# A change to a kernel

A Trainium2 kernel in raw Bass. Each change is traced through the code before it is run; then its result is given, and at the end why.

## The inputs

From the reference program:

~~~python
D_MODEL = 1024
BATCH = 1
SEQ = 512
DEPTH = 1
GRID_W = 64
N_MEM = 256
HEAD_DIM = 64
NA_HEADS = 6
NA_WIDTH = NA_HEADS * HEAD_DIM
NA_WIN_ROWS = 8
NA_WIN_COLS = 16
RW_HEADS = 6
RW_WIDTH = RW_HEADS * HEAD_DIM
DECAY_LORA = 64
AAA_LORA = 64
GATE_LORA = 128
MEM_HEADS = 4
MEM_WIDTH = MEM_HEADS * HEAD_DIM
N_BRANCH = 3
N_EXPERTS = 16
EC_CAPACITY = 2
EXPERT_FF = 2 * D_MODEL
RMS_EPS = 1e-6
GN_EPS = 64e-5
IN_WIDTHS = (NA_WIDTH, NA_WIDTH, NA_WIDTH, RW_WIDTH, RW_WIDTH, RW_WIDTH, DECAY_LORA, AAA_LORA, GATE_LORA, MEM_WIDTH, D_MODEL, D_MODEL, D_MODEL)
D_IN = sum(IN_WIDTHS)
CHUNK = 64
MIX_A_WIDTH = D_MODEL // 2
MIX_B_WIDTH = D_MODEL - MIX_A_WIDTH
A_GROUPS = 8
A_GROUP_DIM = MIX_A_WIDTH // A_GROUPS
A_BLOCK = 128
B_HEADS = 8
B_HEAD_DIM = MIX_B_WIDTH // B_HEADS
B_LEFT_CHUNKS = 8
B_BAND = (B_LEFT_CHUNKS + 1) * CHUNK
REL_CLIP = 128
PEER_HEADS = 8
PEER_NKEYS = 128
PEER_EXPERTS = PEER_NKEYS * PEER_NKEYS
PEER_QDIM = 256
PEER_HALF = PEER_QDIM // 2
EPS = 1e-6
def setup_inputs(seed=0):
    out = dict(first_inputs(seed))
    for name, value in second_inputs(seed + 1).items():
        if name != "x":
            out[name + "_2"] = value
    return out
def setup_inputs(seed=0):
    import zlib
    import numpy as np
    out = dict(_drawn_inputs(seed))
    spreads = {}
    factors = {'norm_mix_g': 3.11,
     'norm_mem_g': 8.0,
     'na_rpb': 5.493,
     'rw_mu_w': 7.635,
     'rw_w2': 2.843,
     'rw_a0': 3.193,
     'rw_k_k': 27.675,
     'rw_k_a': 4.714,
     'rw_ln_g': 23.326,
     'rw_ln_b': 18.137,
     'norm_ffn_g': 3.375,
     'ln_mix_g_2': 3.97,
     'gmlp_norm_g_2': 20.282,
     'q_norm_g_2': 8.0,
     'k_norm_g_2': 8.0,
     'rel_bias_2': 24.149,
     'ln_ffn_g_2': 64.0,
     'gmlp_b_s_2': 3.545}
    for name, (base, spread) in spreads.items():
        noise = np.random.default_rng([zlib.crc32(name.encode()), seed]).standard_normal(out[name].shape)
        drawn = base * np.exp(spread * noise) if base else spread * noise
        out[name] = jnp.asarray(drawn.astype(out[name].dtype))
    for name, factor in factors.items():
        out[name] = (out[name] * factor).astype(out[name].dtype)
    return out
~~~

## The kernel

This version passes the check below. Parts that the changes do not touch are left out, as marked.

~~~python
import itertools
import math
# ... lines 3 to 9 stand in the diff
    0, 128, 256, 512, 896, 960, 992, 1280, 1792, 1920, 2432, 2560, 2688, 2696)
(K_MIX, K_MEM, K_FFN, K_MIX2, K_FFN2, K_MU, K_MUWA, K_W0, K_A0, K_KK, K_KA, K_RK, K_LNG, K_LNB, K_QN, K_KN, K_END) = (
    0, 8, 16, 24, 32, 40, 58, 60, 66, 72, 75, 78, 81, 84, 87, 88, 89)
BASE = 16512
# ... lines 14 to 19 stand in the diff
class Counts:
    def __init__(self):
        self.point, self.total, self.strict = {}, {}, False
    def set(self, name, sem, n):
        if not self.strict:
            assert self.point.get(name, (sem,))[0] is sem, name
            self.point[name] = (sem, n)
class Engine:
    def __init__(self, e, counts, sem):
        self.e, self.c, self.sems, self.seen = e, counts, sem, {}
        self.sem, self.n, self.link = None, 0, None
    def signals(self, name):
        self.sem, self.n = self.sems[name], 0
    def wait_ge(self, *names):
        for name in names:
            if name in self.c.point:
                self.at_least(*self.c.point[name])
            else:
                assert not self.c.strict, name
    def at_least(self, sem, n):
        if self.seen.get(id(sem), 0) < n:
            self.e.wait_ge(sem, n)
            self.seen[id(sem)] = n
    def own(self):
        if self.n:
            self.at_least(self.sem, self.n if self.link is None else self.link)
    def done(self, inst, name=None):
        inst.then_inc(self.sem, 1)
# ... lines 48 to 50 left out
    def mark(self, name):
        self.c.set(name, self.sem, self.n)
    def dma(self, out, in_, sem, name):
        s = self.sems[sem]
# ... lines 55 to 64 stand in the diff
        i = self.e.matmul(out, l, r, start=st, stop=sp, skip_group_check=True)
        if name is not None:
            self.done(i, name)
    def tr(self, out, in_, ident, name=None):
        i = self.e.transpose(out, in_, ident[0:in_.shape[0], 0:in_.shape[0]])
        if name is not None:
            self.done(i, name)
    def split(self, out, pairs, name, st=True, sp=True):
# ... lines 73 to 77 left out
class Lanes(Engine):
    def tt(self, o, a, b, op, name=None, free=False):
        free or self.own()
        self.done(self.e.tensor_tensor(o, a, b, op), name)
    def ts(self, o, a, s1, op, s2=None, op2=None, name=None, free=False):
        free or self.own()
        if op2 is None:
            self.done(self.e.tensor_scalar(o, a, s1, None, op), name)
        else:
            self.done(self.e.tensor_scalar(o, a, s1, s2, op, op2), name)
    def stt(self, o, a, sc, b, o0, o1, name=None, free=False):
        free or self.own()
        self.done(self.e.scalar_tensor_tensor(out=o, in0=a, scalar=sc, in1=b, op0=o0, op1=o1), name)
    def cp(self, o, a, name=None, free=False):
        free or self.own()
        self.done(self.e.tensor_copy(o, a), name)
# ... lines 94 to 102 left out
    def ttr(self, o, a, b, scale, start, o0, o1, acc, name=None, free=False):
        free or self.own()
        self.done(self.e.tensor_tensor_reduce(out=o, in0=a, in1=b, scale=scale, scalar=start, op0=o0, op1=o1, accum_out=acc), name)
# ... lines 106 to 118 left out
    def act(self, o, a, f, name=None, **k):
        self.own()
        self.done(self.e.activation(o, a, f, **k), name)
# ... lines 122 to 124 left out
    def next(self, tag="", skip=0):
        self.n += skip
        n, k = self.n, len(self.ids)
        self.n += 1
        before = [(self.name, n - k)] if n >= k else list(self.first)
        return self.ids[n % k], (self.name, n), before
def bc(ap, n):
    return ap.to_broadcast(list(ap.shape[:-1]) + [n])
def pair(ap):
    return ap.rearrange("p (a b) -> p a b", a=2)
# ... lines 135 to 141 stand in the diff
        names = "abcd"[:len(shape)]
        return a.rearrange("p (" + " ".join(names) + ") -> p " + " ".join(names), **dict(zip(names, shape)))
    def A(name, off, *shape, dt=F32):
        assert D0 + off + int(np.prod(shape)) <= O_TAIL, (name, off, shape)
        return T(name, D0 + off, *shape, dt=dt)
    def L(name, off, *shape, dt=F32):
        return T(name, O_TAIL + off, *shape, dt=dt)
# ... lines 149 to 154 stand in the diff
    small = T("small", O_SMALL, 192)
    ring = [T(f"ring{i}", O_RING + 2048 * (NS - 1 - i), 2048) for i in range(NS)]
    X = T("x", O_X, 4, 1024)
# ... lines 158 to 211 left out
        dv.tt(lo, w, hi.bitcast(F32), SUB, name=("wlo", n))
# ... lines 213 to 215 left out
    def pe_start(pe):
        pe.signals("pe_in")
        for i2 in range(2):
            for c in range(8):
                pe.wait_ge("ident", ("xn_a", 2 * i2), ("xn_a", 2 * i2 + 1))
# ... lines 221 to 294 left out
    def po_start(po):
        po.signals("pool_rw")
        po.fill(small[:, 8:9], 1.0, name="one_a")
        po.wait_ge(("hlo", 7), ("tr_h", 7))
# ... lines 299 to 312 left out
        turn = Turn("fill", FB, [("evict_in", 10)])
# ... lines 314 to 329 left out
        for _ in range(MEM_LAG):
# ... lines 331 to 337 left out
        for half in range(2):
# ... lines 339 to 367 left out
        for _ in range(MEM_LAG - 2):
            yield
        turn = Turn("fill", FB)
        turn.n = 38
# ... lines 372 to 378 left out
    def ac_filler(ac):
        turn = Turn("fill", FB)
        free = [None, None]
        for m in range(35):
# ... lines 383 to 390 left out
            if free[q] is not None:
                ac.wait_ge(free[q])
# ... lines 393 to 396 left out
            if 6 <= m < 9:
# ... lines 398 to 403 left out
                if free[q] is not None:
                    ac.wait_ge(free[q])
# ... lines 406 to 415 left out
        ac.act(sc, sc, ACT.Sqrt, name="mem_std")
        for _ in range(MEM_LAG - 1):
# ... lines 418 to 425 left out
        for half in range(2):
# ... lines 427 to 463 left out
        before = iter(())
# ... lines 465 to 473 left out
        for _ in before:
# ... lines 475 to 488 left out
        b, use, before = turn.next()
# ... lines 490 to 506 left out
    def ac_prep(ac, turn, d):
        ac.signals(f"act_rw{d}")
        gone = 0
        def upto(n):
            nonlocal gone
            step, gone = n - gone, n
# ... lines 513 to 534 left out
        b, use, _ = turn.next()
# ... lines 536 to 541 left out
        ac.act(T5, T5, ACT.Exp, scale=-DECAY, name=("e0", d))
        ac.act(T3, T4, ACT.Exp, scale=DECAY, name=("e1", d))
        ac.act(T4, T4, ACT.Exp, scale=-DECAY, name=("e2", d))
# ... lines 545 to 547 left out
    def dv_prep(dv, turn, d):
# ... lines 549 to 552 left out
        def upto(n):
            nonlocal gone
            step, gone = n + 2 * d - gone, n + 2 * d
# ... lines 556 to 573 left out
        turn.next(skip=5)
# ... lines 575 to 578 left out
        dv.tt(T5, T4, T3, SUB, name=("e0_in", d))
# ... lines 580 to 586 left out
        dv.tt(K, K, P1, MUL, name=("k_new", d))
# ... lines 588 to 594 left out
        dv.tt(T2, T2, T1, MUL, name=("b_vec", d))
# ... lines 596 to 619 left out
    def po_prep(po, d):
        if d == 0:
            po.wait_ge(("evict_in", 10), ("proj", 10))
        else:
            po.wait_ge(("y_ps", 0, 7), ("state", 0, 7))
        po.fill(SS[0], 0.0, name=("zero_state", d))
# ... lines 626 to 638 left out
    def pe_matrix(pe, turn, d, j):
# ... lines 640 to 656 left out
        for n, src in enumerate((None, T2, K, VV)):
# ... lines 658 to 682 left out
        for n in range(1, 6):
# ... lines 684 to 691 left out
            for g in range(2):
                b, use, before = turn.next()
                pe.wait_ge(("x", d, j, n, g), ("tt", d, j, n - 1, g), *before)
                for i in range(3):
                    for q in range(2):
                        x, tt = X1[HALF[1 - q], 3 * g + i, :], TT[HALF[1 - q], 3 * g + i, :]
                        last = (i, q) == (2, 1)
# ... lines 699 to 702 left out
        b, use, before = turn.next()
# ... lines 704 to 721 left out
        b, use, before = turn.next()
# ... lines 723 to 758 left out
        b, use, _ = turn.next()
# ... lines 760 to 771 left out
        b, use, _ = turn.next()
# ... lines 773 to 789 left out
        for _ in range(4):
# ... lines 791 to 795 left out
        level(dv, BT[1], slice(0, 6), 1, M4, name=("masked", d, j, 1))
# ... lines 797 to 825 left out
    def pe_chunks(pe, turn, d, j):
        M4, ATok, At, U0 = bufs(j)
        for q in range(2):
# ... lines 829 to 832 left out
            for e in range(2):
                b, use, before = turn.next()
                pe.wait_ge(("at", d, j, q), ("state", d, n - 1) if n else ("zero_state", d), *before)
# ... lines 836 to 909 left out
        for _ in range(6):
# ... lines 911 to 937 left out
        turn = Turn("pb", PB, [("evict_in", 10), ("hlo", 7)])
# ... lines 939 to 944 left out
        turn = Turn("pb", PB)
# ... lines 946 to 951 left out
        turn = Turn("pb", PB)
# ... lines 953 to 960 left out
    def halve(dv, src, hi, lo, name=None):
        dv.cp(hi, src)
        dv.tt(lo, src, hi.bitcast(F32), SUB, name=name)
# ... lines 964 to 1019 left out
        ps, use, before = out_bank(("var",))
# ... lines 1021 to 1058 left out
        ps, use, _ = out_bank(("var",))
# ... lines 1060 to 1080 left out
        ac.act(N5, lg, ACT.Sigmoid, name="sig_g")
# ... lines 1082 to 1089 left out
        st, tt = mid_turns()
        between = pe_out(pe)
# ... lines 1092 to 1125 left out
        st, tt = mid_turns()
        between = dv_out(dv)
# ... lines 1128 to 1159 left out
        st, tt = mid_turns()
        between = ac_out(ac)
# ... lines 1162 to 1205 left out
    def ac_btile(ac, m, tile, taken, n0=0):
# ... lines 1207 to 1240 left out
        turn = Turn("out", list(range(8)), MID_END)
# ... lines 1242 to 1251 left out
        turn = Turn("wo", list(range(7)), [("out", 23)])
# ... lines 1253 to 1291 left out
        turn = Turn("out", list(range(8)))
# ... lines 1293 to 1315 left out
        turn = Turn("wo", list(range(7)))
# ... lines 1317 to 1337 left out
    def ac_norm(ac, i, junk, sq, col0=0, of=None):
# ... lines 1339 to 1342 left out
        ac.act(q, q, ACT.Sqrt, name=(sq, "std", i))
# ... lines 1344 to 1370 left out
    two, picks, from_first = A("two", 22688, 2, 128), A("picks", 22944, 32), A("from_first", 22976, 8)
# ... lines 1372 to 1397 left out
        return next(n for n in range(192) if n not in EXTRA and turn_of(n) == r)
# ... lines 1399 to 1416 left out
    def po_moe(po):
        po.signals("pool_moe")
        for i in range(4):
            po.wait_ge(("xn1", i))
            po.dma(h_dram.rearrange("(a p) f -> p a f", p=128)[:, i, :], XN1[:, i, :], f"h_stored{i // 2}", ("h_stored", i))
        for c in range(8):
            if c == 0:
                po.wait_ge("route_end", ("h_stored", 1), ("h_stored", 3))
            if c == 1:
                po.wait_ge(("moe", 3))
            if c >= 2:
                po.wait_ge(("x_ps", c - 2))
# ... lines 1429 to 1434 left out
        for _ in range(5):
# ... lines 1436 to 1440 left out
        for _ in range(3):
# ... lines 1442 to 1519 left out
        for n, src in enumerate((top, idxf)):
# ... lines 1521 to 1533 left out
        dv.cp(ii8, ti8, name="route_end")
# ... lines 1535 to 1570 left out
    def ac_moe(ac):
        ac.signals("act_moe")
        ac.wait_ge("logits")
        ac.act(lgt, lgt, ACT.Exp, name="exp_r")
        xt = Turn("moe_x", XBK)
        xt.next()
        b, use, _ = xt.next()
# ... lines 1578 to 1581 left out
        for c in range(8):
# ... lines 1583 to 1598 left out
            for n in range(2):
                ac.wait_ge(("down_ps", c))
                if c >= 2:
                    ac.wait_ge(("put_ps", c - 2, 3, 1))
# ... lines 1603 to 1609 stand in the diff
    gate_sq, gate_sp = M("gate_sq", 14336, 512), [M(f"gate_sp{i}", 14848 + 512 * i, 512) for i in range(2)]
    QT = [M("query0", 4096, 16, 256), M("query1", 23600, 16, 256)]
    sk = M("sub_keys", 8192, 16, 128)
    k2_, v2 = M("k_2", 10240, 4, 512), M("v_2", 12288, 4, 512)
    gT, aT = M("g_t", 14336, 8, 256), M("a_t", 16384, 8, 256)
    uv, fT = M("gate_uv", 18432, 2, 2, 512), M("f_t", 18432, 8, 256)
# ... lines 1616 to 1626 left out
    TILES = 22
    Q0, K0, V0, GV0, GU0, O0, P0 = 0, 2, 4, 6, 8, 10, 14
# ... lines 1629 to 1636 left out
    def sp_tile2(sp, s):
        if s < NS:
            sp.wait_ge(("moe", (186, 186, 191)[s]))
        elif s < 13:
            sp.wait_ge(("w2lo", s - NS))
        elif s < 15:
            sp.wait_ge(("used", 8))
        elif s < 17:
            sp.wait_ge(("used", 27 - s))
        else:
            sp.wait_ge(("used", s - 2))
        sem = f"early{s - 13}" if s in (13, 14) else f"ring{(s + 1) % NS if s < 13 else s % 2}"
        sp.dma(place2(s), I["wt2"][SEQ[s] if s < 10 else s % TILES], sem, ("tile2", s))
# ... lines 1650 to 1652 left out
    def sp_first(sp):
# ... lines 1654 to 1679 left out
        sp.dma(sk, I["skT"].rearrange("p (a b) -> p a b", a=16), "sub_keys", "sub_keys")
        sp_tile2(sp, 15)
# ... lines 1682 to 1687 stand in the diff
        for m in range(6):
            sp_tile2(sp, TILES + m)
# ... lines 1690 to 1695 left out
        for h in range(2, 8):
            sp_bias(sp, h)
            if h < 5:
# ... lines 1699 to 1704 stand in the diff
        yield from ((("q", j), 2 + j) for j in range(2))
        yield ("out", 5), 6
        yield from ((("k", j), 4 + j) for j in range(2))
# ... lines 1708 to 1710 left out
        yield from ((key, b) for key, b in ((("out", 6), 7), (("out", 7), 6), (("out", 8), 7), (("o", 0), 6), (("out", 9), 6), (("o", 1), 7),
                                            (("o", 2), 6), (("o", 3), 7), (("sp", 0), 6), (("sp", 1), 7)))
# ... lines 1713 to 1726 left out
    def pe_first(pe, few):
# ... lines 1728 to 1760 left out
        def rows_of_query(i):
            b, use, before = few.next()
            w = w8(place2(P0))
            pe.wait_ge(("tile2", P0), ("f_t", i, 0), ("f_t", i, 1), *before)
# ... lines 1765 to 1856 left out
        b, use, before = few.next()
        w = w8(place2(P0 + 1))
        pe.wait_ge(("tile2", P0 + 1), ("f_t", 1, 0), ("f_t", 1, 1), *before)
# ... lines 1860 to 1866 left out
    def ac_first(ac, few):
        ac.signals("act_mix2")
        sc = st8[:, 8:10]
        def out(s):
# ... lines 1871 to 1874 left out
            ac.wait_ge(("used", s), "n_inv")
# ... lines 1876 to 1879 left out
        def high(s):
            ac.wait_ge(("tile2", s), ("used", s - 2))
# ... lines 1882 to 1895 left out
        ac.act(W2S[1][0], w8(place2(1)), ACT.Copy, name=("w2hi", 1))
# ... lines 1897 to 1941 left out
        ac.act(sc, sc, ACT.Sqrt, name=("gv_std", 0))
# ... lines 1943 to 1951 left out
        ac.act(q, q, ACT.Sqrt, name=("x3", "std", 0))
# ... lines 1953 to 1959 left out
        def rows_of_query(i):
            b, use, _ = few.next()
            ac.wait_ge(("used", P0) if i else ("qrow_ps", 0))
# ... lines 1963 to 1971 left out
        def scores(h):
            b, use, _ = few.next()
            ac.wait_ge(("score_ps", 0, h))
# ... lines 1975 to 1981 left out
        for half in (1, 0):
# ... lines 1983 to 1987 left out
        ac.act(q, q, ACT.Sqrt, scale=1.0 / 1024, bias=EPS_C, name=("x3", "std", 1))
        ac.wait_ge(("x3", "inv", 1))
# ... lines 1990 to 1993 left out
        b, use, _ = few.next()
        ac.wait_ge(("used", P0 + 1))
# ... lines 1996 to 2000 left out
    def dv_first(dv, few):
# ... lines 2002 to 2028 left out
        def head_scale(x):
            dv.wait_ge(("qk_std", 0, x))
            dv.recip(hs, hs)
            for j in range(2):
                wj = qk[:, j, x, :].rearrange("p (a b) -> p a b", b=64)
# ... lines 2034 to 2039 stand in the diff
        moe_add(1)
# ... lines 2041 to 2111 left out
        for half in range(2):
# ... lines 2113 to 2119 left out
        for half in range(2):
# ... lines 2121 to 2131 left out
        ps, use, _ = FIRST["f", 0, 1]
        dv.wait_ge(("f_ps0", 0, 1))
        for x in range(4):
            c = 4 + x
# ... lines 2136 to 2142 stand in the diff
                dv.wait_ge(("x3", "std", 1))
                dv.recip(q, q, name=("x3", "inv", 1))
        dv.wait_ge(("ffn_g", 0))
        dv.tt(XN[0], XN[0], rowb, MUL, name=("xn3g", 0))
        for _ in head:
            pass
        dv.wait_ge(("f_ps0", 1, 1))
        dv.tt(XN[1], XN[1], rowb, MUL, name=("xn3g", 1))
        few.next(skip=6)
    UNITS = [(h, j) for h in range(8) for j in range(2)]
    def pe_pass(pe, p, turn, wide):
# ... lines 2154 to 2158 left out
        def project(m):
            b, use, before = wide.next()
            pe.wait_ge(("tile2", TILES * p + m), ("g", p, 5), ("g", p, 7), *before)
# ... lines 2162 to 2165 left out
        for _ in range(4):
# ... lines 2167 to 2227 left out
        for m in range(O0, P0):
            b, use, before = turn.next()
            w = w8(place2(TILES * p + m))
            for j in range(2):
                pe.wait_ge(("tile2", TILES * p + m), ("aT", p, 7), ("aG", p, 1), *before)
# ... lines 2233 to 2247 left out
    def ac_pass(ac, p, turn, wide):
# ... lines 2249 to 2251 left out
        def out(m, dst, f, done, between=()):
            b, use, _ = wide.next()
            yield
            for f_ in between:
# ... lines 2256 to 2262 stand in the diff
        a, b_ = 2 * p, 2 * p + 1
        ac.wait_ge(("t_ps2", 0, 7))
        for j, i in enumerate((a, b_)):
# ... lines 2266 to 2276 left out
        def features(name, src, dst, kcol):
            for c2 in range(4):
                b, use, _ = turn.next()
                if c2 % 2 == 0:
                    ac.wait_ge((src, p, c2))
# ... lines 2282 to 2297 left out
        for j in range(2):
            b, use, _ = turn.next()
            ac.wait_ge(("qk_ps", p, 1, j))
            ac.act(k2_[:, :, 128 * (2 * p + j):128 * (2 * p + j) + 128], PS[b].rearrange("p (a b) -> p a b", a=4), ACT.Copy,
                   scale=col(K_KN), name=use)
# ... lines 2303 to 2356 left out
        ac.act(q, q, ACT.Sqrt, name=("x3_both", "std", p))
# ... lines 2358 to 2362 left out
    def dv_pass(dv, p, turn, wide):
# ... lines 2364 to 2382 left out
        def features(name, src, dst, kcol):
            for c2 in range(4):
                b, use, _ = turn.next()
                if c2 % 2:
                    dv.wait_ge((src, p, c2))
# ... lines 2388 to 2392 left out
        def head_norm(x):
# ... lines 2394 to 2396 left out
            dv.wait_ge(("used", O0))
# ... lines 2398 to 2474 left out
        for m in range(O0, P0):
# ... lines 2476 to 2478 left out
            dv.wait_ge(("used", TILES * p + m))
# ... lines 2480 to 2500 left out
    pf, e12, oh = M("pos_f", 22928, 2, 16), M("pick_i", 22960, 2, 16), M("onehot", 22992, 2, 16, 16)
    eidx = [M(f"eidx{i}", 28208 + 128 * i, 128, dt=I32) for i in range(2)]
    soft, dots = M("soft", 28464, 2, 128), M("dots", 28720, 2, 128)
    sc4, best = M("score", 28976, 2, 2, 128), M("best", 29488, 8, 16)
# ... lines 2505 to 2518 stand in the diff
        for n in range(512):
            s = min((held[s] is not None, held[s] if held[s] is not None else s, s) for s, (_, first, _) in enumerate(ROW_BUFFERS) if n >= first)[2]
            slots.append((s, ROW_BUFFERS[s][2] if held[s] is None else ("sum", held[s])))
# ... lines 2522 to 2529 stand in the diff
        n = 0
        while n < 512:
            group = row_group(n)
            ahead = 16 + min(8, n) + max(0, min(8, (n - 8) // 4))
            need = min(32 * STEPS, STEPS * (ahead + group[-1]) // 16) if n > 2 else STEPS
            while done < need:
                if done >= STEPS + 2 and done % 18 == 11 and p < 8:
                    yield ("p", 0, p)
                    owed.append(("q", 0, p))
                    p += 1
                if done % 18 == 1 and owed:
                    yield owed.pop(0)
                g, step = done // STEPS, done % STEPS
                if step == 20 and g < 31:
                    yield ("s", (g + 1) // 8, (g + 1) % 8)
                if step == 24 and g < 31:
                    yield ("t", (g + 1) // 8, (g + 1) % 8)
                yield ("c", g // 8, g % 8, step)
                done += 1
            for m in group:
                yield ("u", m)
            yield ("w", group)
            if group[-1] == LAST - 1 or group[-1] % 128 == 127 and group[-1] < LAST:
                yield ("out", group[-1] // 128)
            if 127 < n < LAST and n % 128 == ADD_LAG:
                yield ("add", n // 128 - 1)
            if n == LAST + ADD_LAG:
                yield ("add", 3)
            if n - 3 in pass_rows:
                yield ("n",)
            if n in pass_rows:
                yield ("m",)
            if 0 <= n - 190 < 48 and (n - 190) % 6 == 0:
# ... lines 2563 to 2572 stand in the diff
            sp.wait_ge(("last_end", half))
            sp.dma(O.rearrange("(a p) f -> p a f", p=128)[:, 3, q], X[:, 3, q], "out", ("stored", 3 + half))
# ... lines 2575 to 2577 left out
    def pe_peer(pe):
        few = few_turn()
        pe_first(pe, few)
        pe.signals("pe_peer")
        turn, wide, left = second_turns()
        second = pe_pass(pe, 1, turn, wide)
        for ev in peer_order():
            if ev[0] == "m":
                next(second, None)
            elif ev[0] == "p":
# ... lines 2588 to 2591 left out
                pe.wait_ge(("tile2", s), *([("f", p, 5), ("f", p, 7)] if p else [("f_t", 1, 1)]), *before)
# ... lines 2593 to 2603 left out
            elif ev[0] == "w":
                for n in ev[1]:
# ... lines 2606 to 2619 left out
                    if k == 0:
                        pe.wait_ge(*left if i == 0 else [("rows_end", i - 1)])
                    for half in range(2):
                        for r in range(2):
                            to = r if half == 0 else 1 - r
# ... lines 2625 to 2630 stand in the diff
                for r in range(2):
                    to = 1 - r
                    pe.mm(PS[VB[1]][64 * to:64 * to + 64, :], ident[64 * r:64 * r + 64, 64 * r:64 * r + 64],
                          XN[min(i, 2)][64 * r:64 * r + 64, 512:1024], name=("total", i) if r else None)
    def buf_of(n):
        return ROW_BUFFERS[ROW_SLOTS[n][0]][0]
# ... lines 2637 to 2640 left out
    def ac_peer(ac):
        few = few_turn()
        ac_first(ac, few)
        ac.signals("act_peer")
        turn, wide, _ = second_turns()
        second, banks = ac_pass(ac, 1, turn, wide), {}
        for ev in peer_order():
# ... lines 2648 to 2651 left out
            elif ev[0] == "q":
                p, m = ev[1:]
                b, use, _ = banks[("p", p, m)]
                ac.wait_ge(("used", TILES * p + P0 + m))
                ac.act(QT[p][:, 2 * m:2 * m + 2, :], pair(PS[b]), ACT.Copy, name=use)
                ac.mark(("query", p, m))
            elif ev[0] == "t":
                i, h = ev[1:]
                b, use, _ = banks[("s", i, h)]
                ac.wait_ge(("score_ps", i, h))
# ... lines 2662 to 2669 left out
            elif ev[0] == "u":
                n = ev[1]
                group = row_group(n if n < GROW or n >= LAST else n - n % 2)
                if n == group[-1]:
                    i, k = group[0] // 128, group[0] % 128
                    d = dots[:, i % 2, k:k + len(group)]
                    ac.wait_ge(("dot", n))
                    ac.act(d, d, ACT.Gelu_apprx_tanh, name=("gelu", n))
            elif ev[0] == "w":
                for n in ev[1]:
# ... lines 2680 to 2689 stand in the diff
                if i == 3:
                    ac.wait_ge(("total", 2))
                ac.act(XN[min(i, 2)][:, 512:1024], PS[VB[1]], ACT.Copy, name=("crossed", i))
    def dv_choose(dv, i, h):
# ... lines 2694 to 2712 left out
        if i:
            dv.wait_ge(("soft", i - 1, h))
# ... lines 2715 to 2739 left out
        dv.stt(eidx[i % 2][:, 16 * h:16 * h + 16], e12[:, 0, :], 128.0, e12[:, 1, :], MUL, ADD, name=("eidx", i, h))
        yield
        dv.wait_ge(("soft", i, h))
# ... lines 2743 to 2749 stand in the diff
        dv_first(dv, few)
        dv.signals("dve_peer")
        turn, wide, _ = second_turns()
        second = dv_pass(dv, 1, turn, wide)
        head, step = None, dv.n
        for ev in peer_order():
            if ev[0] == "n":
                next(second, None)
            elif ev[0] == "c":
# ... lines 2759 to 2763 left out
                step = dv.n
                dv.link = None
            elif ev[0] == "u":
                n = ev[1]
# ... lines 2768 to 2781 stand in the diff
            x = X[:, 3, 512 * half:512 * half + 512]
            dv.wait_ge(("sum", 511) if half else ("sum_half", 511))
            dv.tt(x, x, PS[b[half]], ADD, name=("last_end", half))
    def po_peer(po):
        for n in range(512):
            i, k = n // 128, n % 128
            s, freed = ROW_SLOTS[n]
# ... lines 2789 to 2795 stand in the diff
        pe_mid(pe)
        pe_merge(pe)
# ... lines 2798 to 2818 left out
    def sp_program(sp):
        sp_start(sp)
        sp_rw(sp)
        sp_mid(sp)
        sp_merge(sp)
# ... lines 2824 to 2829 stand in the diff
    class Semaphores(dict):
# ... lines 2831 to 2834 left out
    for program, kind in ((pe_program, Tensor), (dv_program, Lanes), (ac_program, Scalar), (po_program, Lanes), (sp_program, Engine)):
        program(kind(Still(), counts, sems))
# ... lines 2837 to 2880 left out
def tiles(w):
    k, n = w.shape
# ... lines 2883 to 2888 stand in the diff
    ch = [w[:, 128 * c:128 * c + 128] for c in range(46)]
# ... lines 2890 to 2922 left out
    idx = np.where(ok, np.clip(p - x, -128, 128) + 128, 257)
    abias = np.stack([np.concatenate([f["rel_bias_2"][0, h], low])[idx] for h in range(8)], 1)
    return {
# ... lines 2926 to 2929 left out
        "eg": expert_in(f["w_exp_gate"][0]), "eu": expert_in(f["w_exp_up"][0]),
        "ed": f["w_exp_down"][0].reshape(8, 2, 8, 2, 128, 1024).transpose(0, 2, 4, 1, 3, 5).reshape(8, 8, 128, 4096),
        "rows": np.concatenate([np.broadcast_to(v[None, :], (128, v.shape[0])) for v in
# ... lines 2933 to 2939 stand in the diff
    from concourse.bass_utils import run_bass_kernel_spmd
    nc = bacc.Bacc("TRN2", target_bir_lowering=False, num_devices=1)
    arrays = {k: np.ascontiguousarray(v) for k, v in layouts(inputs).items()}
    I = {k: nc.dram_tensor("in_" + k, v.shape, mybir.dt.from_np(v.dtype), kind="ExternalInput").ap() for k, v in arrays.items()}
# ... lines 2944 to 2947 left out
~~~

## The check

Each version is built for the chip and then run in the instruction-level simulator with its race detector on. The run must end, and the outputs must be finite and agree with the reference within bounds. A version can fail by a data race, a semaphore race, a deadlock, NaN or inf, wrong values, a read of memory that it has not written, or a refusal by the build. The simulator fills memory that was never written with NaN and refuses most reads of bytes that still belong to an earlier tile. The race detector takes semaphore waits and drains, with what follows from them, as order. Queue order serves between TensorE's matmuls and transposes, except in the row-tile case below; on another engine it does not order a compute instruction's write after an earlier compute instruction's read, whatever the distance. It also counts as data races, when nothing orders them, two engines on one PSUM bank and 32-partition quadrant, reads included; two matmuls from different row tiles of one tiling mode into one bank and quadrant; and two Pool instructions in which different Q7 cores both read or both write the same 16 partitions, the cores being counted from each operand's start partition. A wait on an engine's compute instruction covers its earlier compute instructions. Most reads of SBUF or PSUM bytes last written under another tensor's name are refused, padding included.

## Change 1, to the kernel above

~~~diff
--- before.py
+++ after.py
@@ -3,7 +3,7 @@
 import numpy as np
 import concourse.bass as bass
 from concourse import mybir
-F32, F32R, I32, U32 = mybir.dt.float32, mybir.dt.float32r, mybir.dt.int32, mybir.dt.uint32
+F32, F32R, I32, U32, BF16 = mybir.dt.float32, mybir.dt.float32r, mybir.dt.int32, mybir.dt.uint32, mybir.dt.bfloat16
 ACT, ALU, AX = mybir.ActivationFunctionType, mybir.AluOpType, mybir.AxisListType
 ADD, SUB, MUL, MAX = ALU.add, ALU.subtract, ALU.mult, ALU.max
 C_IDENT, C_ONES, C_M4, C_LVL, C_EYE, C_HEADS, C_SPREAD, C_SCAN, C_BD, C_IOTA, C_WM, C_EM, C_ES, C_END = (
@@ -14,6 +14,7 @@
 O_COLS, O_SMALL, O_X, O_RING, D0, O_TAIL = 2696, 2792, 2984, 7080, 13224, 36824
 WORDS = 53208
 NS = 3
+DN, KEYS = 24, 128
 class Still:
     def __getattr__(self, name):
         return lambda *a, **k: self
@@ -55,10 +56,14 @@
         self.c.total[sem] = self.c.total.get(sem, 0) + 16
         self.e.dma_start(out, in_).then_inc(s, 16)
         self.c.set(name, s, self.c.total[sem])
-    def gather(self, out, table, idx, sem, name):
+    def gather(self, out, table, idx, sem, name, last=None):
         s = self.sems[sem]
         self.c.total[sem] = self.c.total.get(sem, 0) + 16
-        self.e.indirect_dma_start(out, None, table, bass.IndirectOffsetOnAxis(ap=idx, axis=0)).then_inc(s, 16)
+        at = bass.IndirectOffsetOnAxis(ap=idx, axis=0)
+        if last is None:
+            self.e.indirect_dma_start(out, None, table, at).then_inc(s, 16)
+        else:
+            self.e.indirect_dma_start(out, None, table, at, bounds_check=last, oob_is_err=False).then_inc(s, 16)
         self.c.set(name, s, self.c.total[sem])
 class Tensor(Engine):
     def mm(self, out, l, r, st=True, sp=True, name=None):
@@ -135,7 +140,7 @@
 def block_program(nc, I, O):
     def T(name, off, *shape, dt=F32):
         n = int(np.prod(shape))
-        assert off + n <= WORDS, (name, off, shape)
+        assert off + n // (2 if dt == BF16 else 1) <= WORDS, (name, off, shape)
         a = nc.alloc_sbuf_tensor_at(name, [128, n], dt, offset=BASE + 4 * off, align_bytes=4)[:, :]
         if len(shape) == 1:
             return a
@@ -149,6 +154,7 @@
     PS = [nc.alloc_psum_tensor(f"ps{i}", [128, 512], F32)[:, :] for i in range(8)]
     p_dram = nc.dram_tensor("p_scratch", (128, 35 * 512), F32, kind="Internal").ap()
     h_dram = nc.dram_tensor("h_scratch", (512, 1024), F32, kind="Internal").ap()
+    xt_dram = nc.dram_tensor("xt_scratch", (128, 2048), F32, kind="Internal").ap()
     cons = T("cons", 0, C_END)
     ident, ones = cons[:, 0:128], cons[:, C_ONES:C_ONES + 128]
     cols = T("cols", O_COLS, K_END)
@@ -1603,7 +1609,7 @@
                 ac.act(YE[c % 2][:, 512 * n:512 * n + 512], PS[DBK[n]], ACT.Copy, name=("ye", c))
             xt.next(skip=7)
     def M(name, off, *shape, dt=F32):
-        assert off + int(np.prod(shape)) <= WORDS - D0, (name, off, shape)
+        assert off + int(np.prod(shape)) // (2 if dt == BF16 else 1) <= WORDS - D0, (name, off, shape)
         return T(name, D0 + off, *shape, dt=dt)
     XN = [M(f"xn{i}", o, 1024) for i, o in enumerate((0, 1024, 14336, 15360))]
     TN = [M(f"xn_mix{i}", 16384 + 1024 * i, 1024) for i in range(2)]
@@ -1682,6 +1688,8 @@
         sp_tile2(sp, 16)
         sp.wait_ge(("xn3g", 1))
         sp.dma(rowb, I["rows"][:, 0:1024], "row_gain", ("final_g", 1))
+        sp.wait_ge(("f_t", 0, 0), ("f_t", 0, 1), ("f_t", 1, 0), ("f_t", 1, 1))
+        sp.dma(xt_dram.rearrange("p (a b) -> p a b", a=8), fT, "feature_rows", "xt_saved")
         for s in range(17, 22):
             sp_tile2(sp, s)
     def sp_second(sp):
@@ -1699,6 +1707,12 @@
                 sp_tile2(sp, TILES + 7 + h)
         for m in range(12, 22):
             sp_tile2(sp, TILES + m)
+        sp.wait_ge("xt_saved", ("used", TILES + P0 - 1))
+        sp.dma(XT0, xt_dram.rearrange("p (a b) -> p a b", a=8), "feature_rows", "xt0")
+    def sp_dense(sp):
+        for d in range(DN):
+            sp.wait_ge(("dense_ps", d - 2) if d >= 2 else ("used", 2 * TILES - 2 + d))
+            sp.dma(DT[d % 2], I["peer_dense"][d], f"dense{d % 2}", ("dense", d))
     def first_uses():
         yield from ((("g", c2), 4 + c2) for c2 in range(4))
         yield from ((("out", s), s % 2) for s in range(5))
@@ -2034,6 +2048,7 @@
                 dv.tt(wj, wj, bc(hs[:, 8 * j:8 * j + 8].rearrange("p (a b) -> p a b", b=1), 64), MUL, name=("qk_n", 0, x))
         dv.ts(QS_C, col(K_QN), 0.125, MUL, name="q_scale")
         dv.fill(EPS_C, 1e-6, name="eps")
+        dv.cp(keys_b, cons[:, C_IOTA:C_IOTA + KEYS])
         low(0)
         moe_add(0)
         gained(0)
@@ -2136,7 +2151,7 @@
             dv.ts(fT[:, c, 0:128], ps[:, 128 * x:128 * x + 128], col(K_FFN2 + c), MUL, name=use)
         dv.mark(("f_t", 0, 1))
         head = dv_choose(dv, 0, 0)
-        for step in range(STEPS - 2):
+        for step in range(STEPS - 3):
             next(head)
             if step == 13:
                 q = st8[:, 1:2]
@@ -2256,7 +2271,7 @@
                 f_()
             ac.wait_ge(("used", TILES * p + m))
             if m == GV0:
-                ac.wait_ge(("used", P0 + 7))
+                ac.wait_ge(("used", P0 + 7), "xt_saved")
             ac.act(dst, pair(PS[b]), f, name=use)
             ac.mark(done)
             yield
@@ -2505,14 +2520,25 @@
     diag = [T(f"diag{i}", o, 128) for i, o in enumerate((1792, 1936, 2064, 2192))]
     low, tot, inv = (small[:, 64 + 32 * n:96 + 32 * n] for n in range(3))
     io16 = cons[:, C_IOTA:C_IOTA + 16].rearrange("p (a b) -> p a b", a=1)
+    keys_b, junk = T("keys_b", 128, KEYS, dt=BF16), T("junk", 192, 64)
+    near = [T("near0", 2560, 128), M("near1", 29616, 128)]
+    XT0 = M("xt_0", 16384, 8, 256)
+    DT = [ring[0], ring[1]]
+    G0 = [M("gate_e0", 10240, 128, DN), M("gate_e1", 4096, 128, DN)]
+    eq_b = [M(f"eq_b{i}", 13312 + 4 * DN * i, DN, 8, dt=BF16) for i in range(2)]
+    gk_b = [M(f"gk_b{i}", 13312 + 8 * DN + 12 * DN * i, 3, DN, 8, dt=BF16) for i in range(2)]
+    jk_b = [M(f"jk_b{i}", 20480 + 512 * i, KEYS, 8, dt=BF16) for i in range(2)]
+    keys_j, keys_i = M("keys_j", 27696, KEYS, 8, dt=BF16), T("keys_i", 2320, DN, 8, dt=BF16)
+    ij_b = [T(f"ij_b{i}", 256 + 320 * i, 2, 128, dt=BF16) for i in range(2)]
+    g_b = [T(f"g_b{i}", 384 + 320 * i, 3, 128, dt=BF16) for i in range(2)]
+    pick_u, pick_f, g_rest = M("pick_u", 21760, 2, 128, dt=U32), M("pick_f", 22016, 2, 128), M("g_rest", 22272, 128)
+    AD = [T(f"dense_a{i}", 1280 + 256 * i, 256) for i in range(2)]
     EARLY = [M(f"gb{i}", 29744 + 2048 * i, 2048) for i in range(5)] + [M("gb5", 2048, 2048)]
-    MIDDLE = [M(f"gb{6 + i}", o, 2048) for i, o in enumerate((10240, 12288, 16384))]
     THIRD = T("gb9", O_RING, 2048)
-    LATE = [T(f"gb{10 + i}", O_RING + 2048 * (NS - 1 - i), 2048) for i in range(2)] + [M("gb12", 18432, 2048)]
-    STEPS, GROW, ADD_LAG, LAST = 27, 244, 2, 504
+    LATE = [M("gb12", 18432, 2048)]
+    STEPS, GROW, ADD_LAG, LAST = 28, 244, 2, 504
     VB = [6, 7]
     ROW_BUFFERS = [(t, 0, None) for t in EARLY[2:]] + [(THIRD, 0, ("used", 10)), (EARLY[0], 0, ("used", 13)), (EARLY[1], 0, ("used", 14))]
-    ROW_BUFFERS += [(t, 172, ("used", TILES + P0 - 1)) for t in MIDDLE]
     ROW_BUFFERS += [(t, GROW, ("used", 2 * TILES - 1)) for t in LATE]
     def row_slots():
         held, slots = [None] * len(ROW_BUFFERS), []
@@ -2522,8 +2548,33 @@
             held[s] = n
         return slots
     ROW_SLOTS = row_slots()
+    def near_only(n):
+        freed = ROW_SLOTS[n][1]
+        return n < 256 and freed is not None and freed[0] == "sum"
     def row_group(n):
         return (n,) if n < GROW or n >= LAST else (n, n + 1)
+    def dense_steps():
+        at = {}
+        def put(row, *ev):
+            at.setdefault(row if row < GROW else row - row % 2, []).append(ev)
+        for i, row in enumerate((196, 227)):
+            put(row, "la", i)
+            put(row + 1, "lt", i)
+            put(row + 3, "lb", i)
+        for m in range(32):
+            row = 201 + 2 * m + (4 if m > 15 else 0)
+            put(row, "gj", m)
+            put(row + 2, "gm", m)
+            if m % 2:
+                put(row + 4, "ge", m // 2)
+        for d in range(DN):
+            row = 274 + 8 * d
+            put(row, "dh", d)
+            put(row + 2, "da", d)
+            put(row + 4, "dp", d)
+        put(274 + 8 * DN + 2, "de")
+        return at
+    DENSE = dense_steps()
     def peer_order():
         done, p, owed = STEPS, 2, []
         pass_rows = [24 + 31 * k // 10 for k in range(-1, 52)]
@@ -2563,10 +2614,11 @@
                 yield ("p", 1, (n - 190) // 6)
             if 0 <= n - 194 < 48 and (n - 194) % 6 == 0:
                 yield ("q", 1, (n - 194) // 6)
+            yield from DENSE.get(n, ())
             n = group[-1] + 1
     def sp_peer(sp):
         for i in range(3):
-            sp.wait_ge(("rows_end", i))
+            sp.wait_ge(("rows_end", i), *([("dense_end", i)] if i < 2 else []))
             sp.dma(O.rearrange("(a p) f -> p a f", p=128)[:, i, :], X[:, i, :], "out", ("stored", i))
         for half in range(2):
             q = slice(512 * half, 512 * half + 512)
@@ -2625,6 +2677,34 @@
                             pe.mm(PS[VB[half]][64 * to:64 * to + 64, :], diag[n % 4][64 * r:64 * r + 64, 64 * r:64 * r + 64],
                                   rows_[64 * r:64 * r + 64, 1024 + 512 * half:1536 + 512 * half], k == 0, k == 127 or n == LAST - 1,
                                   ("sum", n) if half and r else None)
+            elif ev[0] == "lt":
+                i = ev[1]
+                b, use, before = turn.next()
+                pe.wait_ge(("pick_f", i), *before)
+                for x, src in enumerate((pick_f[:, 0, :], pick_f[:, 1, :], soft[:, i, :])):
+                    pe.tr(PS[b][:, 128 * x:128 * x + 128], src, ident, ("turned_ps", i) if x == 2 else None)
+            elif ev[0] == "gm":
+                m = ev[1]
+                if m % 2 == 0:
+                    gate_bank = turn.next()
+                pe.wait_ge(("keyed", m), *gate_bank[2])
+                for t in range(8):
+                    o = PS[gate_bank[0]][:, DN * (8 * (m % 2) + t):DN * (8 * (m % 2) + t) + DN]
+                    for x in range(3):
+                        pe.mm(o, jk_b[m % 2][:, :, t], gk_b[m % 2][:, x, :, t], x == 0, x == 2, ("spread_ps", m) if x == 2 and t == 7 else None)
+            elif ev[0] == "dh":
+                d = ev[1]
+                b, use, before = few.next()
+                pe.wait_ge(("dense", d), "xt0", *before)
+                for k in range(8):
+                    pe.mm(PS[b][:, 0:256], DT[d % 2][:, 128 * k:128 * k + 128], XT0[:, k, :], k == 0, k == 7, ("dense_h", d) if k == 7 else None)
+            elif ev[0] == "dp":
+                d = ev[1]
+                pe.wait_ge(("dense_a", d), ("gate_e", 15), ("gate_e", 14), ("listed", 1))
+                for i in range(2):
+                    for half in range(2):
+                        pe.mm(PS[2 * i + half], AD[d % 2][:, 128 * i:128 * i + 128], DT[d % 2][:, 1024 + 512 * half:1536 + 512 * half],
+                              d == 0, d == DN - 1, ("dense_ps", d) if i and half else None)
             elif ev[0] == "out":
                 i = ev[1]
                 pe.wait_ge(("crossed", i))
@@ -2680,10 +2760,31 @@
                     i, k = n // 128, n % 128
                     d = dots[:, i % 2, k:k + 1]
                     ac.wait_ge(("inv", i, k // 16))
-                    ac.act(d, d, ACT.Copy, scale=soft[:, i % 2, k:k + 1], name=("weight", n))
+                    ac.act(d, d, ACT.Copy, scale=(near[i][:, k:k + 1] if i < 2 else soft[:, i % 2, k:k + 1]), name=("weight", n))
                     if n >= 4:
                         ac.wait_ge(("sum", n - 4))
                     ac.act(diag[n % 4], ident, ACT.Copy, scale=d, name=("diag", n))
+            elif ev[0] == "lt":
+                turn.next()
+            elif ev[0] == "gm":
+                if ev[1] % 2 == 0:
+                    gate_bank = turn.next()
+            elif ev[0] == "ge":
+                m = ev[1]
+                b, use, _ = gate_bank
+                ac.wait_ge(("spread_ps", 2 * m + 1))
+                if m >= 8:
+                    ac.wait_ge(("score_ps", 1, 7))
+                ac.act(G0[m // 8][:, 16 * (m % 8):16 * (m % 8) + 16, :], PS[b][:, 0:16 * DN].rearrange("p (a b) -> p a b", a=16), ACT.Copy, name=use)
+                ac.mark(("gate_e", m))
+            elif ev[0] == "dh":
+                d = ev[1]
+                b, use, _ = few.next()
+                ac.wait_ge(("dense_h", d))
+                if d >= 2:
+                    ac.wait_ge(("dense_ps", d - 2))
+                ac.act(AD[d % 2], PS[b][:, 0:256], ACT.Gelu_apprx_tanh, name=use)
+                ac.mark(("dense_g", d))
             elif ev[0] == "out":
                 i = ev[1]
                 ac.wait_ge(("sum", min(128 * i + 127, LAST - 1)), ("dot", 128 * min(i, 2) + 127))
@@ -2743,7 +2844,13 @@
         dv.recip(inv[:, g:g + 1], tot[:, g:g + 1])
         yield
         e = soft[:, i % 2, 16 * h:16 * h + 16]
-        dv.ts(e, e, inv[:, g:g + 1], MUL, name=("inv", i, h))
+        if i >= 2:
+            dv.ts(e, e, inv[:, g:g + 1], MUL, name=("inv", i, h))
+            yield
+        else:
+            dv.ts(e, e, inv[:, g:g + 1], MUL)
+            yield
+            dv.stt(near[i][:, 16 * h:16 * h + 16], e12[:, 0, :], float(KEYS - DN), e, ALU.is_lt, MUL, name=("inv", i, h))
         yield
     def dv_peer(dv):
         few = few_turn()
@@ -2768,14 +2875,67 @@
                 i, k = n // 128, n % 128
                 u = buf_of(n)[:, 0:1024]
                 dv.wait_ge(("row", n), ("xn3g", i))
-                dv.ttr(u, u, XN[i], 1.0, 0.0, MUL, ADD, dots[:, i % 2, k:k + 1], name=("dot", n), free=True)
+                if i < 2:
+                    dv.ttr(junk.rearrange("p (a b) -> p a b", a=1).to_broadcast([128, 16, 64]), u.rearrange("p (a b) -> p a b", a=16),
+                           XN[i].rearrange("p (a b) -> p a b", a=16), 1.0, 0.0, MUL, ADD, dots[:, i % 2, k:k + 1], name=("dot", n), free=True)
+                else:
+                    dv.ttr(u, u, XN[i], 1.0, 0.0, MUL, ADD, dots[:, i % 2, k:k + 1], name=("dot", n), free=True)
+            elif ev[0] == "la":
+                i = ev[1]
+                eu = eidx[i].bitcast(U32)
+                dv.ts(pick_u[:, 0, :], eu, 7, ALU.logical_shift_right)
+                dv.ts(pick_u[:, 1, :], eu, KEYS - 1, ALU.bitwise_and)
+                if i:
+                    dv.wait_ge(("turned_ps", 0))
+                dv.cp(pick_f, pick_u, name=("pick_f", i))
+                if i == 0:
+                    dv.cp(keys_j, keys_b.rearrange("p (a b) -> p a b", b=1).to_broadcast([128, KEYS, 8]))
+                    dv.cp(keys_i, keys_b[:, KEYS - DN:KEYS].rearrange("p (a b) -> p a b", b=1).to_broadcast([128, DN, 8]))
+            elif ev[0] == "lt":
+                list_bank = turn.next()
+            elif ev[0] == "lb":
+                i = ev[1]
+                b, use, _ = list_bank
+                dv.wait_ge(("turned_ps", i))
+                g_ = PS[b][:, 256:384]
+                dv.cp(ij_b[i], pair(PS[b][:, 0:256]))
+                dv.cp(g_b[i][:, 0, :], g_)
+                dv.tt(g_rest, g_, g_b[i][:, 0, :], SUB, name=use)
+                dv.cp(g_b[i][:, 1, :], g_rest)
+                dv.tt(g_rest, g_rest, g_b[i][:, 1, :], SUB)
+                dv.cp(g_b[i][:, 2, :], g_rest, name=("listed", i))
+            elif ev[0] == "gj":
+                m = ev[1]
+                i, q = m // 16, slice(8 * (m % 16), 8 * (m % 16) + 8)
+                eq, gk = eq_b[m % 2], gk_b[m % 2]
+                if m >= 2:
+                    dv.wait_ge(("spread_ps", m - 2))
+                dv.tt(eq, keys_i, ij_b[i][:, 0:1, q].to_broadcast([128, DN, 8]), ALU.is_equal)
+                dv.tt(jk_b[m % 2], keys_j, ij_b[i][:, 1:2, q].to_broadcast([128, KEYS, 8]), ALU.is_equal)
+                dv.tt(gk, eq.rearrange("p (x a) b -> p x a b", x=1).to_broadcast([128, 3, DN, 8]),
+                      g_b[i][:, :, q].rearrange("p x (a b) -> p x a b", a=1).to_broadcast([128, 3, DN, 8]), MUL, name=("keyed", m))
+            elif ev[0] == "gm":
+                if ev[1] % 2 == 0:
+                    turn.next()
+            elif ev[0] == "da":
+                d = ev[1]
+                dv.wait_ge(("dense_g", d), ("gate_e", 15))
+                for i in range(2):
+                    a = AD[d % 2][:, 128 * i:128 * i + 128]
+                    dv.tt(a, a, G0[i][:, :, d], MUL, name=("dense_a", d))
+            elif ev[0] == "de":
+                dv.wait_ge(("dense_ps", DN - 1))
+                for i in range(2):
+                    for half in range(2):
+                        x = X[:, i, 512 * half:512 * half + 512]
+                        dv.tt(x, x, PS[2 * i + half], ADD, name=("dense_end", i))
             elif ev[0] == "add":
                 i = ev[1]
                 dv.wait_ge(("total", i))
                 for half in range(2):
                     x = X[:, i, 512 * half:512 * half + 512]
                     dv.tt(x, x, PS[VB[half]], ADD, name=("rows_end", i), free=True)
-        few.n += sum(ev[0] in ("p", "s") for ev in peer_order())
+        few.n += sum(ev[0] in ("p", "s", "dh") for ev in peer_order())
         b = [few.next()[0] for _ in range(2)]
         dv.link = None
         for half in range(2):
@@ -2789,7 +2949,7 @@
             po.wait_ge(("eidx", i, k // 16))
             if freed is not None:
                 po.wait_ge(freed)
-            po.gather(buf_of(n), I["peer_uv"], eidx[i % 2][:, k:k + 1], f"gb{s}", ("row", n))
+            po.gather(buf_of(n), I["peer_uv"], eidx[i % 2][:, k:k + 1], f"gb{s}", ("row", n), KEYS * (KEYS - DN) - 1 if near_only(n) else None)
     def pe_program(pe):
         pe_start(pe)
         pe_rw(pe)
@@ -2824,6 +2984,7 @@
         sp_moe(sp)
         sp_first(sp)
         sp_second(sp)
+        sp_dense(sp)
         sp_peer(sp)
         for name, n in sorted(sp.c.total.items()):
             sp.at_least(sp.sems[name], n)
@@ -2883,6 +3044,10 @@
     return w.reshape(k // 128, 128, n // 256, 256).transpose(2, 1, 0, 3).reshape(n // 256, 128, (k // 128) * 256)
 def expert_in(w):
     return w.reshape(8, 2, 4, 2, 128, 2, 1024).transpose(0, 5, 2, 4, 1, 3, 6).reshape(8, 2, 4, 128, 4096)
+def dense_rows(u, v):
+    n = DN * KEYS
+    ut = u[-n:].reshape(DN, KEYS, 8, 128).transpose(0, 3, 2, 1).reshape(DN, 128, 1024)
+    return np.concatenate([ut, v[-n:].reshape(DN, KEYS, 1024)], 2)
 def layouts(a):
     f = {k: np.asarray(v) for k, v in a.items()}
     w = f["w_in"][0]
@@ -2933,7 +3098,7 @@
                                 (f["norm_final_g"], f["ln_ffn_g_2"][0], f["gmlp_norm_g_2"][0])], 1),
         "wsT": f["gmlp_w_s_2"][0].transpose(2, 0, 1).reshape(128, 1024), "bsT": f["gmlp_b_s_2"][0].T,
         "skT": f["peer_sub_keys_2"][0].reshape(16, 128, 128).transpose(2, 0, 1).reshape(128, 2048),
-        "peer_uv": np.concatenate([f["peer_u_2"][0], f["peer_v_2"][0]], 1),
+        "peer_uv": np.concatenate([f["peer_u_2"][0], f["peer_v_2"][0]], 1), "peer_dense": dense_rows(f["peer_u_2"][0], f["peer_v_2"][0]),
     }
 def kernel(**inputs):
     import concourse.bacc as bacc
~~~

### Trace

1. Hunks in order.
- BF16 joins the dtypes, and DN=24 and KEYS=128 are added.
- `gather` takes an optional bounds check with `oob_is_err=False`.
- `T` and `M` halve the size of bf16 tensors in their asserts. `xt_dram` is new.
- `sp_first` saves fT to DRAM. `sp_second` reloads it as XT0, and `sp_dense` streams DT through ring[0] and ring[1].
- `dv_first` fills keys_b, and its loop runs STEPS-3 times instead of STEPS-2.
- ACT's gate at GV0 also waits "xt_saved".
- New tensors lie in the cons area, at D0+4096, 10240, 13312, 16384, 20480 to 22400 and 27696, and near1 at 29616. The MIDDLE row buffers and two LATE ones go.
- STEPS goes from 27 to 28.
- `near_only`, `dense_steps` and the events la, lt, lb, gj, gm, ge, dh, da, dp and de are added to PE, ACT and DVE.
- ACT's weight scale reads near for i<2. `dv_choose` gains one yield. The ttr for i<2 writes junk. `few.n` counts dh. The layouts gain peer_dense.

2. Space in the cons area, in words. keys_b is 128..192, junk 192..256, ij_b 256..384 and 576..704, g_b 384..576 and 704..896. AD is 1280..1792, the diags are 1792..1920 and 1936..2320, io16 is 1920..1936, keys_i is 2320..2416 and near0 is 2560..2688. Nothing overlaps and cols starts at 2696. In M, best ends at 29616, near1 ends at 29744 and gb0 starts there. The last EARLY buffer ends at 39984, which is WORDS-D0. G0[0] is 10240..13312, eq_b starts at 13312, each eq_b is 96 words, and gk_b is 13504..14080, so these are adjacent and disjoint. Layout closes.

3. Does the source of keys_b survive? `dv.cp(keys_b, cons[:, C_IOTA:C_IOTA + KEYS])` reads 1920..2048, and diag1 starts at 1936. ACT writes the diags only after `("inv", i, k // 16)`, a DVE point later in the stream than this copy, so the read comes first. Who last read ones at 128..256 is in left-out lines.

4. PSUM for the dense accumulators is banks 0 to 3, while VB is 6 and 7. `dp` starts at row 278, after pass 1 and its gates. `dp` waits ("gate_e", 15) and ("gate_e", 14). The few turn and its banks are left out. A spread group takes 16*24=384 fp32 columns, which fits one bank. The turned rows take 384 columns as well. Each gm matmul group completes its three terms before the next opens, so `first_mm` clearing does no harm.

5. The yield count of `dv_choose`. Both branches add exactly one yield, so 27 steps become 28. `for step in range(STEPS - 3)` still makes 25 calls, as 27-2 did, and `for _ in head: pass` ends the rest. The reciprocal of `q` at step 13 is unmoved. Generator counts agree.

6. What else hangs on STEPS? `peer_order` starts `done, p, owed = STEPS, 2, []`, so done starts at 28 with g=1 and step 0. The query events are timed by an unchanged line: `if done >= STEPS + 2 and done % 18 == 11 and p < 8`. Before the change the threshold was 29, and 29 % 18 = 11, so ("p",0,2) came at done=29. Now the threshold is 30, so done=29 is skipped and the next value with remainder 11 is 47. Question: does head 2 still get its query in time?

7. By hand, for the old order. p events come at 29, 47, 65, 83, 101, 119. q events (`done % 18 == 1 and owed`) come at 37, 55, 73, 91, 109, 127. ("s",0,h) is at 27(h-1)+20, giving 47 for h=2, 74 for h=3, 101 for h=4. Each q precedes its s: 37<47, 55<74, 73<101.

8. For the new order. p events come at 47 (m=2), 65, 83 and on. At done=37 owed is empty, so nothing is popped. q events come at 55 (m=2), 73 (m=3), 91 (m=4). s events are at 28(h-1)+20: 48 for h=2, 76 for h=3, 104 for h=4. Step 24 yields ("t",0,2) at done=52. The emitted order is therefore p(0,2) at 47, s(0,2) at 48, t(0,2) at 52 and q(0,2) at 55. Head 3 has 73<76 and is in order; only head 2 is inverted.

9. Is query 2 what head 2 reads? PEER_QDIM is 256 and one tile has 256 columns. ACT writes `QT[p][:, 2 * m:2 * m + 2, :]` and marks `("query", p, m)`, two halves of one head. Queries 0 and 1 are made in `pe_first` through P0 and P0+1, and p starts at 2, so no earlier code makes query 2. The PE lines for "s" (2593 to 2603) are left out, but scores of head 2 need QT blocks 4 and 5.

10. The engines at this point. ACT issues in order. At t(0,2) it has `ac.wait_ge(("score_ps", i, h))`, satisfied only by PE's s(0,2). PE's s(0,2) needs ("query",0,2), and that mark follows ACT's copy in q(0,2), which stands after t(0,2) in ACT's own stream. ACT waits for PE and PE waits for ACT. The names exist from the first, non-strict walk, so no assert stops it; the waits are real numbers that cannot be met. Row grouping does not alter the relative order, since PE and ACT walk the same list. Were the unseen PE lines without the wait, the read would instead race with, or precede, the write of QT.

11. The remaining places, briefly. The ttr for i<2 writes junk with a zero step and `free=True`, so consecutive ttrs write the same words with no wait. The check text speaks of a write after an earlier read, and these are write after write, so this stays possible rather than certain.

12. Skipped gathers leave an older row in the buffer. `near_only` demands a freed tuple starting with "sum", so the buffer has held a row and its values are finite. near's `is_lt` 104.0 on e12's first index then zeroes the weight. The limit 128*104-1 matches. The dense half takes experts of the last 24 keys, as `u[-n:]`. keys_i from keys_b[104:128] agrees.

13. DT reuse. `dense_ps` d-2 guards ring[d%2], and AD is guarded by the same wait on ACT. The `da` product waits dense_g. X gets the dense part after dense_ps 23, and SP waits dense_end for i<2. These close.

14. Weighing. The inversion at done 48, 52 and 55 holds on every schedule and comes early in the peer phase. It makes a cycle between ACT and PE. The junk writes are a weaker candidate, and a run that never ends fails in any case. The forecast is a deadlock.

Verdict before the run: it deadlocks (chance of passing: 5 in 100).

### Result

The version was refused by the build.

~~~text
AssertionError: ISA TENSOR_TENSOR_REDUCE output 0 (junk_237): the access pattern [[64, 128], [0, 16], [1, 64]] ([step, count] pairs, steps in elements) names some elements more than once. No semaphore wait can go between two writes of one instruction, and bass does not define which of them stays (an accumulating DMA loses additions). Name each element once, or split the instruction into several, each waiting for the one before to complete.
  line 3005, in _: dv_program(Lanes(e, counts, sems))
  line 2966, in dv_program: dv_peer(dv)
  line 2879, in dv_peer: dv.ttr(junk.rearrange("p (a b) -> p a b", a=1).to_broadcast([128, 16, 64]), u.rearrange("p (a b) -> p a b", a=16),
  line 110, in ttr: self.done(self.e.tensor_tensor_reduce(out=o, in0=a, in1=b, scale=scale, scalar=start, op0=o0, op1=o1, accum_out=acc), name)
~~~

## Trying a fix

Step 11 touched this `ttr` but doubted only the order between instructions. In the refused pattern, 128 is partitions; [0, 16] and [1, 64] write 1024 products over 64 words, each named 16 times by one instruction. `to_broadcast` on `junk` set it off. Writing `u` back would destroy the intact row that a skipped gather leaves behind, so 1024 separate words are needed. `EARLY[5]` supplies them if it leaves `ROW_BUFFERS`; row 0's wait covers the same history as its first gather. Dropping `free=True` orders successive junk writes. Among printed outputs, none of the others broadcasts. Steps 6 to 10 also found the query inversion: `STEPS + 2` became 30 and misses 29. `STEPS + 1` restores p, q, s, t at 29, 37, 48, 52.

~~~diff
--- before.py
+++ after.py
@@ -2521,5 +2521,5 @@
     low, tot, inv = (small[:, 64 + 32 * n:96 + 32 * n] for n in range(3))
     io16 = cons[:, C_IOTA:C_IOTA + 16].rearrange("p (a b) -> p a b", a=1)
-    keys_b, junk = T("keys_b", 128, KEYS, dt=BF16), T("junk", 192, 64)
+    keys_b = T("keys_b", 128, KEYS, dt=BF16)
     near = [T("near0", 2560, 128), M("near1", 29616, 128)]
     XT0 = M("xt_0", 16384, 8, 256)
@@ -2535,9 +2535,10 @@
     AD = [T(f"dense_a{i}", 1280 + 256 * i, 256) for i in range(2)]
     EARLY = [M(f"gb{i}", 29744 + 2048 * i, 2048) for i in range(5)] + [M("gb5", 2048, 2048)]
+    junk = EARLY[5][:, 0:1024]
     THIRD = T("gb9", O_RING, 2048)
     LATE = [M("gb12", 18432, 2048)]
     STEPS, GROW, ADD_LAG, LAST = 28, 244, 2, 504
     VB = [6, 7]
-    ROW_BUFFERS = [(t, 0, None) for t in EARLY[2:]] + [(THIRD, 0, ("used", 10)), (EARLY[0], 0, ("used", 13)), (EARLY[1], 0, ("used", 14))]
+    ROW_BUFFERS = [(t, 0, None) for t in EARLY[2:5]] + [(THIRD, 0, ("used", 10)), (EARLY[0], 0, ("used", 13)), (EARLY[1], 0, ("used", 14))]
     ROW_BUFFERS += [(t, GROW, ("used", 2 * TILES - 1)) for t in LATE]
     def row_slots():
@@ -2585,5 +2586,5 @@
             need = min(32 * STEPS, STEPS * (ahead + group[-1]) // 16) if n > 2 else STEPS
             while done < need:
-                if done >= STEPS + 2 and done % 18 == 11 and p < 8:
+                if done >= STEPS + 1 and done % 18 == 11 and p < 8:
                     yield ("p", 0, p)
                     owed.append(("q", 0, p))
@@ -2877,6 +2878,5 @@
                 dv.wait_ge(("row", n), ("xn3g", i))
                 if i < 2:
-                    dv.ttr(junk.rearrange("p (a b) -> p a b", a=1).to_broadcast([128, 16, 64]), u.rearrange("p (a b) -> p a b", a=16),
-                           XN[i].rearrange("p (a b) -> p a b", a=16), 1.0, 0.0, MUL, ADD, dots[:, i % 2, k:k + 1], name=("dot", n), free=True)
+                    dv.ttr(junk, u, XN[i], 1.0, 0.0, MUL, ADD, dots[:, i % 2, k:k + 1], name=("dot", n))
                 else:
                     dv.ttr(u, u, XN[i], 1.0, 0.0, MUL, ADD, dots[:, i % 2, k:k + 1], name=("dot", n), free=True)
~~~

Each output element is now named once, and the gathered `u` half stays finite for skipped rows. Six row buffers remain before `GROW` and seven after; the oldest row's sum precedes the next use, so no new cycle follows. The query order returns. The added own-engine wait counts only earlier work. The remaining risk is a fault the refusal hid: PSUM banks of left-out turns, the overwritten `ones`, or the build's view of the new bf16 and integer operations. Chance of passing: 60 in 100.

The patched version passed the check.

The run confirms that the patched version builds and passes; it was not run on a chip. The patch cures the refused output and keeps the dense path. `STEPS + 1` passed only together with the rest, so that hunk is not proven alone. `own()` waits for the latest Vector instruction, where the previous `ttr` would do. Given up: row buffer `gb5`. Two alternating halves of it would be another place, but each `ttr` would then still need a wait for the one two before it.

## Why change 1 failed

The deciding rule comes from the message: an instruction's output must name each element once. The Trainium skill's page "DMA: Bandwidth & Descriptors" states the same for a DMA's destination and lets a source repeat. That nobody reads `junk`, and that the wanted result lies in `dots`, does not matter, because the builder tests the output pattern itself. Before the change, `dv.ttr(u, u, XN[i], ...)` wrote the products back over `u`, one element for each product.

On a chip. The build refuses this version, so no program exists and nothing reaches a chip.

The trace in hindsight. Step 11 had the right line and asked the wrong question. It looked at consecutive instructions and never counted the writes within one output; the call to `to_broadcast` on the first argument shows this before any run.

Step 14 then put a run-time cycle first, though a build refusal comes before any run.

The inversion of steps 6 to 10 recounts correctly, but no run shows whether it deadlocks, and the PE lines for "s" are left out. The patched version does not have it: `done >= STEPS + 1` admits done = 29, so the query of head 2 comes before its scores.

The reuse between instructions that step 11 suspected is ordered too: without `free=True`, each `ttr` with i < 2 first waits on its own engine.

To carry over. When a change shrinks a discarded output to a scratch tile with `to_broadcast`, count the elements that one instruction's output pattern names against those the tile holds. A zero step with a count above 1 in a free dim can stand on a source, as in this kernel's other `to_broadcast` calls, but not on an output, even when nobody reads the result; an output whose rows overlap names elements twice in the same way.
